# A change to a kernel

A Trainium2 kernel in Tile. Each change is traced through the code before it is run; then its result is given, and at the end why.

## The inputs

From the reference program:

~~~python
D_MODEL = 1024
BATCH = 1
SEQ = 1024
DEPTH = 2
CTX_LEN = 256
GRID_W = 64
D_MIX = D_MODEL
D_SSD = D_MIX // 2
SSD_HEAD_DIM = 64
SSD_HEADS = D_SSD // SSD_HEAD_DIM
SSD_GROUPS = 2
SSD_HPG = SSD_HEADS // SSD_GROUPS
SSD_STATE = 128
SSD_CONV = 3
SSD_CHUNK = 128
D_S5 = D_MIX - D_SSD
S5_CH = 16
S5_GROUPS = D_S5 // S5_CH
S5_STATE = 64
FFN_CONV = 3
D_FF = 2816
XBC_DIM = D_SSD + 2 * SSD_GROUPS * SSD_STATE
D_PROJ = D_SSD + XBC_DIM + 2 * SSD_HEADS + D_S5
NORM_EPS = 1e-6
kernel_name = 'hybrid_bidir_ssd_s5_flow_block'
~~~

The reference program's inputs, by name, type and shape:

~~~text
x: float32 [1, 1024, 1024]
c: float32 [1, 1024]
ctx: float32 [1, 256, 1024]
c_ctx: float32 [1024]
w_ada: float32 [2, 1024, 6144]
b_ada: float32 [2, 6144]
g_pre_mix: float32 [2, 1024]
g_post_mix: float32 [2, 1024]
g_pre_ffn: float32 [2, 1024]
g_post_ffn: float32 [2, 1024]
w_in: float32 [2, 1024, 2064]
ssd_conv_w: float32 [2, 3, 1024]
ssd_conv_b: float32 [2, 1024]
ssd_dt_bias: float32 [2, 2, 8]
ssd_a_log: float32 [2, 2, 8]
ssd_d: float32 [2, 8]
ssd_norm_g: float32 [2, 512]
s5_a_re: float32 [2, 2, 32, 64]
s5_a_im: float32 [2, 2, 32, 64]
s5_log_dt: float32 [2, 2, 32]
s5_b_re: float32 [2, 32, 64, 16]
s5_b_im: float32 [2, 32, 64, 16]
s5_c_re: float32 [2, 32, 16, 64]
s5_c_im: float32 [2, 32, 16, 64]
s5_d: float32 [2, 512]
s5_glu_w: float32 [2, 512, 512]
s5_glu_b: float32 [2, 512]
w_out: float32 [2, 1024, 1024]
ffn_w_up: float32 [2, 1024, 5632]
ffn_conv_w: float32 [2, 3, 5632]
ffn_conv_b: float32 [2, 5632]
ffn_w_down: float32 [2, 2816, 1024]
~~~

## The kernel

This version passes the check below. Parts that the changes do not touch are left out, as marked.

~~~python
import itertools
import math
from contextlib import ExitStack
import concourse.bass as bass
import concourse.tile as tile
from concourse import mybir
from concourse._compat import with_exitstack
F32 = mybir.dt.float32
F32R = mybir.dt.float32r
I32 = mybir.dt.int32
AF = mybir.ActivationFunctionType
OP = mybir.AluOpType
AX = mybir.AxisListType
P = 128
D = 1024
KT = D // P
SEQ = 1024
CTX = 256
TOK = SEQ + CTX
DEPTH = 2
NCH = TOK // P
NG = 32
GP = 16
# ... lines 24 to 27 left out
CA = TOK // 8 + GAP
# ... lines 29 to 34 left out
def dap(t, offset, dims):
    return bass.AP(tensor=t.tensor, offset=t.offset + offset, ap=[list(d) for d in dims])
class Queue:
    def __init__(self, kern, eng):
        self.kern, self.eng, self.last = kern, eng, None
    def __getattr__(self, name):
        f = getattr(self.eng, name)
        def call(*a, **k):
            i = f(*a, **k)
            if self.last is not None:
                self.kern.order(i, self.last)
            self.tail = i
            return i
        return call
class Ahead:
    def __init__(self, todo):
        self.todo, self.ready = list(todo), []
    def fetch(self):
        if self.todo:
            self.ready.append(self.todo.pop(0)())
    def __call__(self, fetch=True):
        if not self.ready:
            self.fetch()
        w = self.ready.pop(0)
        if fetch:
            self.fetch()
        return w
class Steps:
    def __init__(self, todo):
        self.todo, self.out, self.gen = list(todo), None, None
    def begin(self):
        self.out, self.gen = [], iter(())
        if self.todo:
            self.gen = self.todo.pop(0)(self.out)
            next(self.gen)
    def step(self):
        next(self.gen, None)
    def take(self):
        if self.out is None:
            self.begin()
        for _ in self.gen:
            pass
        out = self.out
        self.begin()
        return out
class Steps:
    def __init__(self, todo):
        self.todo, self.out, self.gen = list(todo), None, None
    def begin(self):
        self.out, self.gen = [], iter(())
        if self.todo:
            self.gen = self.todo.pop(0)(self.out)
            next(self.gen)
    def step(self):
        next(self.gen, None)
    def take(self):
        if self.out is None:
            self.begin()
        for _ in self.gen:
            pass
        out = self.out
        self.begin()
        return out
class Kern:
    def __init__(self, ctx, tc, I, out):
        self.ctx, self.tc, self.nc, self.I, self.out = ctx, tc, tc.nc, I, out
        self.dff = I["ffn_w_down"].shape[1]
        self.pe, self.sp = Queue(self, tc.nc.tensor), Queue(self, tc.nc.sync)
        self.bg, self.fg, self.late, self.flags, self.fgn, self.ytb = [], [], [], set(), 1, 2
        self.hold = None
        self.pause = False
    def pools(self):
        tc, ctx = self.tc, self.ctx
        self.const = ctx.enter_context(tc.tile_pool(name="const", bufs=1))
        self.par = ctx.enter_context(tc.tile_pool(name="par", bufs=2))
        self.tiny = ctx.enter_context(tc.tile_pool(name="tiny", bufs=1))
        self.wp = ctx.enter_context(tc.tile_pool(name="wp", bufs=2))
        self.act = ctx.enter_context(tc.tile_pool(name="act", bufs=1))
        self.units, self.unit_of = list(range(33)), {}
        self.psm = ctx.enter_context(tc.tile_pool(name="psm", bufs=4, space=bass.MemoryType.PSUM))
        self.pss = ctx.enter_context(tc.tile_pool(name="pss", bufs=4, space=bass.MemoryType.PSUM))
        self.dram = ctx.enter_context(tc.tile_pool(name="dram", bufs=1, space=bass.MemoryType.DRAM))
    def pool(self, name, bufs=1, **kw):
        return self.tc.tile_pool(name=name, bufs=bufs, reuse_waits="tile", **kw)
    def tick(self, n=1):
        for _ in range(n):
            late, self.late = self.late, []
            for k, f in late:
                if k:
                    self.late.append((k - 1, f))
                else:
                    f()
            for _ in range(self.fgn):
                while self.fg and next(self.fg[0], StopIteration) is StopIteration:
                    self.fg.pop(0)
            while self.bg and not self.pause:
                it = self.bg.pop(0)
                if next(it, StopIteration) is not StopIteration:
                    self.bg.append(it)
                    break
# ... lines 135 to 144 left out
    def flag(self, name, it):
        self.flags.add(name)
        def run():
            yield from it
            self.flags.discard(name)
        return run()
    def psum(self, name="ps"):
        return self.pss.tile([P, 512], F32, name=name, tag="ps")
# ... lines 153 to 169 left out
    def vexp(self, out, x, shape, pool=None):
# ... lines 171 to 186 left out
        s1, s2 = mk("ve_s1", I32), mk("ve_s2", I32)
# ... lines 188 to 190 left out
        v.tensor_scalar(s1, h, 127.0, 8388608.0, op0=OP.add, op1=OP.mult)
        v.tensor_scalar(s2, k, 127.0, 8388608.0, op0=OP.add, op1=OP.mult)
        v.scalar_tensor_tensor(q, q, 1.0, s1.bitcast(F32), op0=OP.add, op1=OP.mult)
        v.tensor_tensor(out, q, s2.bitcast(F32), op=OP.mult)
# ... lines 195 to 232 left out
    def s5_tables(self, l, pool, pa):
        nc, I = self.nc, self.I
        v = nc.vector
        lam = self.par.tile([P, 2, 3, 32], F32, name="lam", bufs=1)
        pw = pool.tile([P, 2, 9, 32], F32, name="pw")
# ... lines 238 to 240 left out
        if True:
            if True:
# ... lines 243 to 253 left out
                step = pa.tile([32, 2], F32, name="step")
# ... lines 255 to 298 left out
                fr = pa.tile([P, 2, 32], F32, name="fr")
# ... lines 300 to 320 left out
        T = dict(lam=lam, wt=self.dram.tile([P, GP, 2, 2, P], F32, name=f"wt{l}"),
                 ct=self.dram.tile([P, NG, 3 * P], F32, name=f"ct{l}"))
        self.T[l] = T
# ... lines 324 to 329 left out
    def s5_tabw(self, l, T, par, pool, engs, G=2, nb=2, lag=0):
        nc = self.nc
        pw, nC, bb, dcol = par
        def put(w, e, d):
            for i in range(0, G, 2):
                ps = self.psum()
                for g in range(2):
                    for j in range(2):
                        self.pe.transpose(ps[:, (2 * g + j) * P:(2 * g + j + 1) * P],
                                          w[j][:, i + g].rearrange("p k c -> p (k c)"), self.ident)
                ws = pool.tile([P, 2, 2 * P], F32, name="ws", bufs=3 if lag else 1)
                nc.scalar.copy(ws.rearrange("p g n -> p (g n)"), ps)
                g0 = G * e + i
                self.defer(1, lambda ws=ws, g0=g0: self.sp.dma_start(
                    T["wt"][:, g0:g0 + 2, d].rearrange("p g j n -> p g (j n)"), ws))
# ... lines 345 to 355 left out
    def s5_tabc(self, l, T, par, pool, engs, G=2, nb=2, lag=0):
        nc, v = self.nc, self.nc.vector
        pw, nC, bb, dcol = par
# ... lines 359 to 414 left out
        for _ in range(4 + 4 * lag):
# ... lines 416 to 419 left out
    def s5_inputs(self, T, X, ut, pool):
        nc = self.nc
        nxt = None
        for i in range(9):
            cur, nxt = nxt, []
            if i < 8:
# ... lines 426 to 428 left out
                for g in (2 * i, 2 * i + 1):
                    W = pool.tile([P, 2, 2, P], F32, name="tabW", bufs=3)
# ... lines 431 to 457 left out
        t = pool.tile([P, 2, 4, n], F32, name="sp")
# ... lines 459 to 492 left out
        tail = self.sp.tail
# ... lines 494 to 498 left out
    def s5_out(self, T, ut, xh, yd, pool, c0=0):
# ... lines 500 to 522 left out
            ps = self.psm.tile([P, 512], F32, name="mm")
# ... lines 524 to 538 left out
        nc, I, par = self.nc, self.I, self.par
        v = nc.vector
        pr = self.prs[l] = {}
        rows = par.tile([P, P], F32, name="rows", tag="rows", bufs=3)
        segs = [("b_ada", 48), ("g_pre_mix", 8), ("g_post_mix", 8), ("g_pre_ffn", 8), ("g_post_ffn", 8),
                ("ssd_conv_w", 24), ("ssd_conv_b", 8), ("s5_glu_b", 4), ("ssd_norm_g", 4)]
# ... lines 545 to 551 left out
        ps = self.psum()
# ... lines 553 to 557 left out
        nt = 2 * self.dff // P
        n = 2 * nt
        fc = par.tile([P, 4 * nt], F32, name="fcols")
        fr = [par.tile([P, P], F32, name="frows", tag="rows", bufs=3) for _ in range(2)]
# ... lines 562 to 587 left out
        ps = self.psum()
# ... lines 589 to 593 left out
    def ada(self, l, pr, blocks, n1, ahead, gap=0):
        nc, v = self.nc, self.nc.vector
        if "ada" not in pr:
            pr["ada"] = self.par.tile([P, 48, 2], F32, name="ada")
        w = self.I["w_ada"]
        nb = len(blocks)
        todo = [(i, k) for i in range(nb) for k in range(0, KT, n1)]
        raws, ps = {}, None
        for n in range(len(todo) + ahead):
            if n < len(todo):
                i, k = todo[n]
                if n1 == 1:
                    raw = self.unit(512).unsqueeze(1)
                else:
                    raw = self.wp.tile([P, n1, 512], F32, name="adaw", bufs=1)
# ... lines 609 to 611 left out
            if n >= ahead:
                i, k0 = todo[n - ahead]
                raw = raws.pop(n - ahead)
# ... lines 615 to 627 left out
        ps = self.psum()
# ... lines 629 to 632 left out
        v.tensor_tensor(b4(pr["ada"]), ps[:, :4 * m].rearrange("p (j i r) -> p i j r", j=4, r=2),
                        b4(pr["b_ada"].unsqueeze(2)).to_broadcast([P, nb, 4, 2]), op=OP.add)
    def modvec(self, pr, which, k0=0, k1=KT):
# ... lines 636 to 650 left out
    def split(self, src, nk, n=P, eng=None):
        nc = self.nc
        raw = self.wp.tile([P, KT * P], F32, name="raw")
        hi = self.wp.tile([P, KT * P], F32R, name="whi")
        lo = self.wp.tile([P, KT * P], F32R, name="wlo")
        m = nk * n
        self.sp.last = nc.sync.dma_start(raw[:, :m].rearrange("p (k n) -> p k n", n=n), src)
# ... lines 658 to 661 left out
    def mm3(self, ps, w, a, sl, first=True, last=True):
        mm = self.nc.tensor.matmul
        whi, wlo = w
        for k, (ahi, alo) in enumerate(a):
            mm(ps, whi[:, k], ahi[:, sl], start=first and k == 0, stop=False)
            mm(ps, whi[:, k], alo[:, sl], start=False, stop=False)
            i = mm(ps, wlo[:, k], ahi[:, sl], start=False, stop=last and k == len(a) - 1)
        self.pe.last = i
    def unit(self, n, dt=F32):
        i = self.units.pop(0)
        u = self.act.tile([P, UN], F32, name="unit", tag=f"unit{i}")[:, :n]
        self.unit_of[u.tensor.name] = i
        return u if dt is F32 else u.bitcast(dt)
    def free(self, *ts):
        for t in ts:
            u = self.unit_of.pop(t.tensor.name, None)
            if u is not None:
                self.units.append(u)
    def stats(self, xs, n, pool, bufs=3):
        nc, v = self.nc, self.nc.vector
        tmp = lambda name: pool.tile([P, n], F32, name=name, tag="nt", bufs=bufs)
        acc = tmp("sq")
# ... lines 684 to 688 left out
    def sqsum(self, acc, x, first, tmp):
        if first:
            self.nc.scalar.activation(acc, x, AF.Square)
        else:
            sq = tmp("sqk")
            self.nc.scalar.activation(sq, x, AF.Square)
            self.nc.vector.tensor_tensor(acc, acc, sq, op=OP.add)
    def rsums(self, acc, n, cnt):
        nt = n // P
        ps = self.psum()
# ... lines 699 to 703 left out
    def rms(self, acc, n, cnt):
        nt = n // P
# ... lines 706 to 714 left out
    def segs(self, t0, n):
        c = max(0, min(CTX - t0, n))
        return [(slice(a, b), r) for a, b, r in ((0, c, 1), (c, n, 0)) if a < b]
    def prenorm(self, xs, blk, R, A, B, out, pool, eng=None):
        for k in range(KT):
            out.append(self.split_act(self.normed(xs, k, blk, R, A, B, pool), blk[1], eng))
            yield
# ... lines 722 to 726 left out
    def affine(self, t, x, k, blk, R, A, B):
        t0, n, _ = blk
        self.nc.vector.tensor_tensor(t, x, R, op=OP.mult)
        for sl, r in self.segs(t0, n):
            self.nc.scalar.activation(t[:, sl], t[:, sl], AF.Identity, bias=B[:, k, r:r + 1], scale=A[:, k, r:r + 1])
    def halves(self, src, n, out, pool):
        h = n // 2
        v, g = self.nc.vector, self.nc.gpsimd
        lo, hi = slice(0, h), slice(h, n)
        out += [[] for _ in range(7)]
        for k in range(KT // 2):
            b1, b2 = src(k), src(k + 4)
            t12, t34 = self.unit(n), self.unit(n)
            t1, t2, t3, t4 = t12[:, lo], t12[:, hi], t34[:, lo], t34[:, hi]
            v.tensor_tensor(t1, b1[:, hi], b1[:, lo], op=OP.subtract)
            v.tensor_tensor(t3, b2[:, hi], b1[:, hi], op=OP.subtract)
            v.tensor_tensor(t2, b2[:, hi], t1, op=OP.subtract)
            v.tensor_tensor(t4, b2[:, lo], t2, op=OP.subtract)
            u = self.unit(n, F32R)
            self.nc.scalar.copy(u[:, lo], b1[:, lo])
            g.tensor_tensor(u[:, hi], b1[:, lo], u[:, lo].bitcast(F32), op=OP.subtract)
            out[0].append((u[:, lo], u[:, hi]))
            for t, eng, i, j in ((b2, v, 5, 6), (t12, g, 4, 1), (t34, v, 2, 3)):
                x, y = self.split_act(t, n, eng)
                out[i].append((x[:, lo], y[:, lo]))
                out[j].append((x[:, hi], y[:, hi]))
# ... lines 753 to 760 stand in the diff
        f = lambda t: t[:, :x.shape[1] * P].rearrange("p (k n) -> p k n", n=P)
        hi, lo = f(w[0]), f(w[1])
        self.nc.scalar.copy(hi, x)
        eng.tensor_tensor(lo, x, hi.bitcast(F32), op=OP.subtract)
        return hi, lo
    def left(self, src, out, pool):
        nc, v, g = self.nc, self.nc.vector, self.nc.gpsimd
# ... lines 768 to 774 stand in the diff
        s1, s2 = self.unit(m), self.unit(m)
        put = lambda x, eng: out.append(self.split_to(self.slot(pool), x.rearrange("p (k n) -> p k n", n=P), eng))
        yield
        g.tensor_tensor(s1, a21, a22, op=OP.add)
        put(a11, v)
        yield
        g.tensor_tensor(s2, s1, a11, op=OP.subtract)
        put(s2, v)
        yield
        g.tensor_tensor(a21, a11, a21, op=OP.subtract)
        put(a21, v)
        yield
        put(a22, g)
        yield
        put(s1, v)
        self.free(s1)
        yield
        g.tensor_tensor(s2, a12, s2, op=OP.subtract)
        put(a12, g)
        yield
        put(s2, g)
        self.free(s2)
    def seven(self, w, b, n, ra, rb):
        v = self.nc.vector
        lo, hi = slice(0, n // 2), slice(n // 2, n)
        def mul(i):
            ps = self.psm.tile([P, 512], F32, name="mm")[:, :n // 2]
            self.mm3(ps, w[i], b[i], slice(0, n // 2))
            return ps
        add = lambda o, ps, x: v.tensor_tensor(o, ps, x, op=OP.add)
        self.nc.scalar.copy(ra[:, lo], mul(0))
        yield
        add(ra[:, hi], mul(1), ra[:, lo])
        yield
        add(rb[:, hi], mul(2), ra[:, hi])
        yield
        add(rb[:, lo], mul(3), rb[:, hi])
        yield
        ps = mul(4)
        add(rb[:, hi], ps, rb[:, hi])
        add(ra[:, hi], ps, ra[:, hi])
        yield
        add(ra[:, lo], mul(5), ra[:, lo])
        yield
        add(ra[:, hi], mul(6), ra[:, hi])
        yield
    def split_act(self, t, n, eng=None, new=None):
        hi, lo = new or (self.unit(n, F32R), self.unit(n, F32R))
        self.nc.scalar.copy(hi, t)
        (eng or self.nc.vector).tensor_tensor(lo, t, hi.bitcast(F32), op=OP.subtract)
        return hi, lo
    def residual(self, blk, new):
        t0, n, _ = blk
# ... lines 828 to 832 left out
    def postnorm(self, xs, blk, G, pool, save, res=None, each=None):
        nc, v = self.nc, self.nc.vector
        t0, n, _ = blk
        R = yield from self.stats(xs, n, pool, self.nb)
        for k in range(KT):
            if res:
                xk = res[k]
            else:
                xk = pool.tile([P, n], F32, name="xk", tag="nt")
# ... lines 842 to 851 left out
    def load_block(self, blk, pool, copy):
        t0, n, _ = blk
        xt = pool.tile([P, KT, HB], F32, name="xt", tag="big", bufs=2)
        T = []
        for j in range(n // P):
            tok = t0 + j * P
            for h in range(2):
                t = self.unit(512)
                src = dap(self.I["ctx"], tok * D + 512 * h, [[D, P], [1, 512]]) if tok < CTX else \
# ... lines 861 to 875 left out
        t0, n, _ = blk
# ... lines 877 to 882 left out
            ps = self.psm.tile([P, 512], F32, name="mm")[:, :n]
# ... lines 884 to 886 left out
    def proj_first(self, ws, a):
        o = [[(t0, n, self.psm.tile([P, 512], F32, name="mm")[:, :n]) for t0, n in BLK0[0][2]] for _ in ws]
# ... lines 889 to 893 left out
        def it(pieces):
# ... lines 895 to 898 left out
    def proj_u(self, w, H, m, blocks, ut, pool):
# ... lines 900 to 907 left out
        def put():
            for g in range(8):
                self.sp.dma_start(dap(ut, (8 * m + g) * CA, [[NG * CA, CH], [CH * NG * CA, T8], [1, CA]]),
                                  ub[g * CH:(g + 1) * CH])
        self.defer(0, put)
    def split_dt(self, l):
        nc, g = self.nc, self.nc.gpsimd
        raw = self.wp.tile([P, KT, 16], F32, name="rawdt", tag="raw")
        self.sp.last = nc.sync.dma_start(raw, self.win(l, 1536, 16))
# ... lines 917 to 926 left out
        for _, t0, n, ps in self.proj(w, H, parts):
            h = t0 // HB
            self.nc.scalar.copy(dtT[64 * h:64 * h + 64, t0 - h * HB:t0 - h * HB + n], ps[:64])
    def proj_z(self, l, H, m, w, parts, xbc, pool, tanh=False):
        nc = self.nc
        for _, t0, n, ps in self.proj(w, H, parts):
# ... lines 933 to 962 left out
    def proj_conv(self, W, H, i, parts, xbc, pr, halo, pool, pp, src=None):
# ... lines 964 to 990 left out
    def ssd_pre(self, dtT, pr, cumr, keep, pool, S):
        nc, v = self.nc, self.nc.vector
        W = NCH * 16
# ... lines 994 to 1021 left out
        self.after = v.scalar_tensor_tensor(v3(dA), v3(dt), -1.0, pr["ea"][:, None, :].to_broadcast([P, NCH, 16]),
                               op0=OP.mult, op1=OP.mult)
        yield
        ps = self.psum()
# ... lines 1026 to 1033 left out
        ps = self.psum()
# ... lines 1035 to 1045 left out
        ps = self.psum()
# ... lines 1047 to 1062 left out
        ps = self.psum()
# ... lines 1064 to 1114 left out
    def ssd_loads(self, c, dr, xbc, out, pool):
# ... lines 1116 to 1119 left out
        if out:
            C["R"] = []
            for d in range(2):
                R = pool.tile([P, 8, P], F32, name="R", bufs=5)
# ... lines 1124 to 1129 left out
    def ssd_first(self, C, hf, S, xbc, dr, pool):
# ... lines 1131 to 1146 left out
        for d, hp in ((0, C["hf"]), (1, C["hb"])):
            R = C["R"][d]
# ... lines 1149 to 1165 left out
    def ssd_second(self, C, pr, yp, pool):
# ... lines 1167 to 1174 left out
        Y = pool.tile([P, 4, P], F32, name="Y", tag="yt", bufs=self.ytb)
        nc.gpsimd.tensor_tensor(Y, C["xf"], pr["dcol"].unsqueeze(2).to_broadcast([P, 4, P]), op=OP.mult)
        v.tensor_tensor(Y, v4(yd), Y, op=OP.add)
# ... lines 1178 to 1185 left out
    def ssd_norm(self, yp, tok, xbc, Y, blks, pr, pool):
# ... lines 1187 to 1191 left out
        R = yield from self.stats([yp[:, k] for k in range(4)], 2 * P, pool, 2)
        for b, (t0, n, _) in enumerate(blks):
# ... lines 1194 to 1196 left out
            sl = slice(a - tok, e - tok)
# ... lines 1198 to 1211 left out
    def s5_gate(self, W, G, GS, segs, pieces, Y, pr):
# ... lines 1213 to 1217 left out
                ps = self.psm.tile([P, 512], F32, name="mm")[:, :n]
# ... lines 1219 to 1227 left out
        self.free(*itertools.chain(*GS))
    def wout(self, W, blk, y, new, mt, place=None, done=None):
        nc = self.nc
        a = []
        for k in range(KT):
            a.append(self.split_act(y[k], blk[1], new=place and place(k)))
            self.free(y[k])
        for m in range(KT):
            w = W()
            out = new()
            mt.append(out)
            for o, n in blk[2]:
                ps = self.psm.tile([P, 512], F32, name="mm")[:, :n]
                self.mm3(ps, w, a, slice(o, o + n))
                nc.scalar.copy(out[:, o:o + n], ps)
            if done:
# ... lines 1244 to 1261 stand in the diff
                ft = s * nt + j
                w = self.split(dap(self.I["ffn_w_up"], l * D * F + ft * P, [[F, P], [P * F, KT], [1, P]]), KT, eng=nc.gpsimd if s or l else None)
                c = pool.tile([P, n], F32, name="fc", bufs=self.fcb)
                for o, m in pieces:
                    row = CTX if t0 + o < CTX else 64
                    ps = self.psm.tile([P, 512], F32, name="mm")[:, :m]
                    self.mm3(ps, w, h2, slice(o, o + m))
                    cp = c[:, o:o + m]
                    nc.scalar.activation(cp, ps, AF.Identity, bias=f[3][:, ft:ft + 1], scale=f[1][:, ft:ft + 1])
# ... lines 1271 to 1274 left out
                    v.scalar_tensor_tensor(cr[:, :, :row - 1], pv[:, :, 1:], f[2][:, ft:ft + 1], cr[:, :, :row - 1],
                                           op0=OP.mult, op1=OP.add)
                half.append(c)
                self.tick()
            nc.scalar.activation(half[0], half[0], AF.Silu)
            v.tensor_tensor(half[0], half[0], half[1], op=OP.mult)
            g = pool.tile([P, 2, n], F32R, name="g", bufs=gsz + 1)
            nc.scalar.copy(g[:, 0], half[0])
            v.tensor_tensor(g[:, 1], half[0], g[:, 0].bitcast(F32), op=OP.subtract)
# ... lines 1284 to 1295 stand in the diff
                if gi == 0:
                    acc.append(new())
                self.tick()
                for o, c in pieces:
                    ps = self.psm.tile([P, 512], F32, name="mm")[:, :c]
                    self.mm3(ps, w, [G[j] for j in grp], slice(o, o + c))
                    if gi == 0:
# ... lines 1303 to 1318 stand in the diff
            for s in range(2):
                ft = s * nt + j
                c = pool.tile([P, n], F32, name="fc", bufs=2)
                nc.scalar.activation(c, r[s], AF.Identity, bias=f[3][:, ft:ft + 1], scale=f[1][:, ft:ft + 1])
                half.append(c)
            yield
            for s in range(2):
                ft = s * nt + j
# ... lines 1327 to 1332 left out
                    nc.scalar.activation(half[0], half[0], AF.Silu)
                yield
            v.tensor_tensor(half[0], half[0], half[1], op=OP.mult)
            yield
            g = pool.tile([P, 2, n], F32R, name="g", bufs=gsz + 1)
            nc.scalar.copy(g[:, 0], half[0])
            yield
            v.tensor_tensor(g[:, 1], half[0], g[:, 0].bitcast(F32), op=OP.subtract)
            out += [g[:, 0], g[:, 1]]
# ... lines 1342 to 1348 stand in the diff
                if i in (2, 5):
                    self.tick()
            for _ in post:
# ... lines 1352 to 1359 stand in the diff
            if gi + 1 == ng:
                self.free(*itertools.chain(*itertools.chain(*B)))
                for _ in post:
                    pass
            for m in range(KT):
                if gi + 1 == ng:
                    next(tail, None)
                if m % 2 == 0:
                    raw = self.wp.tile([P, KT * P], F32, name="raw")[:, :len(grp) * 2 * P]
                    raw = raw.rearrange("p (k n) -> p k n", n=2 * P)
                    self.sp.last = nc.sync.dma_start(raw, dap(self.I["ffn_w_down"], (l * self.dff + grp[0] * P) * D + m * P,
                                                              [[D, P], [P * D, len(grp)], [1, 2 * P]]))
                    w = self.wp.tile([P, 2, 4 * P], F32R, name="wd", tag="whi")
                    w = w[:, 0], w[:, 1]
                else:
                    w = self.unit(4 * P, F32R), self.unit(4 * P, F32R)
                wu = w
                w = self.split_to(w, raw[:, :, m % 2 * P:m % 2 * P + P], v if m < 3 or gi + 1 == ng and m % 2 else nc.gpsimd)
                next(post, None)
# ... lines 1379 to 1392 stand in the diff
        return acc
    def mods(self, l, cbs, which, par=False, gap=0):
        if par:
            yield from self.params(l, self.sp)
        yield from self.ada(l, self.prs[l], cbs, 2, 1, gap)
        for w in which:
            self.modvec(self.prs[l], w)
    def chain(self, l, blk, mt, out, pool, res=None):
        pr = self.prs[l]
        A, B = pr["A2"], pr["ada"][:, 24:32]
        tmp = lambda name: pool.tile([P, blk[1]], F32, name=name, tag="nt", bufs=self.nb)
        R = None
        def each(k):
            nonlocal R
            R = R or tmp("sq")
            self.sqsum(R, mt[k], k == 0, tmp)
        if l == DEPTH - 1:
            yield from self.postnorm(mt, blk, pr["G1"], pool, True, res, each)
            yield from self.rms(R, blk[1], D)
        else:
            yield from self.postnorm(mt, blk, pr["G1"], pool, True, res)
            R = yield from self.stats(mt, blk[1], pool, self.nb)
        if l == DEPTH - 1:
# ... lines 1416 to 1434 stand in the diff
        yield from self.rms(R[1], n, D)
        for k in range(KT):
# ... lines 1437 to 1443 stand in the diff
        t0, n, _ = blk
        v = self.nc.vector
        tmp = lambda name: pool.tile([P, 4, P], F32, name=name, tag="nt")
        yield from self.rms(R, n, D)
        for j in range(n // P):
            t = slice(j * P, (j + 1) * P)
            for h in range(2):
                ks = slice(4 * h, 4 * h + 4)
                x, xk = tmp("xs"), tmp("xk")
                self.sp.dma_start(x, md[:, ks, t])
                self.sp.dma_start(xk, self.xd[:, ks, t0 + j * P:t0 + (j + 1) * P])
                yield
                v.tensor_tensor(x, x, R[:, None, t].to_broadcast([P, 4, P]), op=OP.mult)
                for k in range(4):
                    v.scalar_tensor_tensor(x[:, k], x[:, k], G[:, 4 * h + k, 0:1], xk[:, k], op0=OP.mult, op1=OP.add)
# ... lines 1459 to 1466 left out
    def last_out(self, blk, R, G, pool):
        t0, n, _ = blk
        nc, v = self.nc, self.nc.vector
        res, rows, ps, xs = [], {}, {}, []
# ... lines 1471 to 1476 left out
        def tail():
# ... lines 1478 to 1492 left out
        def done(m, x):
            self.sqsum(R, x, m == 0, lambda name: pool.tile([P, n], F32, name=name, tag="nt"))
            nc.scalar.activation(x, x, AF.Copy, scale=G[:, m, 0:1])
            xs.append(x)
            if m == 6:
                keep(0, self.psum)
        def finish():
            keep(1, lambda: self.psm.tile([P, 512], F32, name="mm"))
            yield
            rs = self.rsums(R, n, D)
            for h in range(2):
                for j in range(n // P):
                    ob = rows[j, h]
                    v.scalar_tensor_tensor(ob, ps[j, h], rs[:, j:j + 1], ob, op0=OP.mult, op1=OP.add)
                    self.sp.dma_start(dap(self.out, (t0 - CTX + j * P) * D + h * 512, [[D, P], [1, 512]]), ob)
# ... lines 1508 to 1521 stand in the diff
    def layer(self, l, H):
        nc, dr = self.nc, self.dram
        pr = self.prs[l]
        last = l == DEPTH - 1
        g = nc.gpsimd
        blks = BLK1 if last else BLK0
        yd = dr.tile([512, T8, CA], F32, name=f"yd{l}")
        xh = dr.tile([GP, 2, P, 2, CA], F32, name=f"xh{l}")
# ... lines 1530 to 1534 left out
        pz = [(0, CTX, HB - CTX)] + p1 if last else p0 + p1
        halo = self.par.tile([P, 8, 2], F32, name="halo")
        lefts, es = ExitStack(), ExitStack()
# ... lines 1538 to 1540 left out
        W = Ahead([tile_(4 + i) for i in range(0 if l else 3, 4)] +
# ... lines 1542 to 1546 left out
        with self.inp0 if l == 0 else ExitStack() as es0:
# ... lines 1548 to 1557 left out
            T = self.T[l]
# ... lines 1559 to 1583 left out
        X = px.tile([P, 2, 32, CA + 1], F32, name="X")
        with self.pool(f"inb{l}", side="right") as pool:
            conv = lambda i, p, pp=None: self.proj_conv(W, H, i, p, xbc, pr, halo, pool, pp)
            with self.pool(f"si{l}") as pu:
                it = self.s5_inputs(T, X, ut, pu)
# ... lines 1589 to 1606 left out
            post = lefts.enter_context(self.pool(f"sp{l}"))
# ... lines 1608 to 1639 left out
        Y, mt = [[None] * KT for _ in range(2)], []
# ... lines 1641 to 1645 left out
        def work():
# ... lines 1647 to 1652 left out
            segs = [blks[0][2], [(0, blks[1][1])]]
# ... lines 1654 to 1656 left out
            G, GS = [[], []], [[], []]
# ... lines 1658 to 1690 left out
        bg = work()
        def fill(it, n):
            for _ in range(n):
                next(it, None)
# ... lines 1695 to 1698 left out
        for t in range(NCH + 2):
# ... lines 1700 to 1716 left out
            if t == 8:
                bg = itertools.chain(bg, self.wout(W, blks[0], Y[0], lambda: self.unit(blks[0][1]), mt))
            n = (4,4,5,5,5,5,5,3,2,2,2,2)[t]
            fill(bg, n // 2)
            for i in old:
                next(i, None)
            fill(bg, n - n // 2)
            if t > 6:
                self.tick(1)
        for i in norms:
            fill(i, 5)
        fill(bg, 100)
        rights.close()
        while self.bg:
            self.tick()
        self.nb = 3
        pn = es.enter_context(self.pool(f"n{l}", self.nb))
# ... lines 1734 to 1767 stand in the diff
            fill(ch, 3)
            if last and i < 5:
                LW.step()
# ... lines 1771 to 1812 stand in the diff
        fs.close()
        return H
    def run(self):
        nc, tc = self.nc, self.tc
        self.pools()
        self.consts()
        self.xd = self.dram.tile([P, KT, TOK], F32, name="xd")
        self.prs = [None] * 2
        self.T = [None] * 2
        H = [[], []]
        v, g = nc.vector, nc.gpsimd
        self.keep0 = self.open_keep(0)
        self.tabs = ExitStack()
        pt = self.tabs.enter_context(self.pool("tp0", side="right"))
        def run(it):
# ... lines 1828 to 1834 left out
        with self.pool("r0", side="right") as pool, self.pool("nr0", 3, side="right") as p2, self.pool("s5a0") as pa:
# ... lines 1836 to 1841 left out
            ada = [self.ada(0, pr[0], range(h, 4, 2), 1, 16) for h in range(2)]
            ws = []
# ... lines 1844 to 1862 left out
            R = run(st)
            run(ada[0])
            self.modvec(pr[0], "A1", 0, 4)
            pn = self.prenorm(xt, BLK0[0], R, pr[0]["A1"], pr[0]["ada"], H[0], p2, g)
# ... lines 1867 to 1885 left out
            R = run(st)
            tp = run(tb)
# ... lines 1888 to 1891 left out
        self.tab = ExitStack()
# ... lines 1893 to 1898 left out
        self.fg = [self.flag("tabs", tabs())]
        self.bg = [self.mods(0, range(4, 12), ("G1", "A2", "G2"), False, 1)]
        for l in range(DEPTH):
            H = self.layer(l, H)
# ... lines 1903 to 1911 left out
def kernel(**inputs):
# ... lines 1913 to 1924 left out
    for i, (shape, dtype) in enumerate(_OUTS):
        dt = _mybir.dt.from_np(_np.dtype(dtype))
        outs.append(nc.dram_tensor(f"out_{i}_dram", shape, dt, kind="ExternalOutput").ap())
# ... lines 1928 to 1931 left out
~~~

## The check

Each version is built for the chip and then run in the instruction-level simulator with its race detector on. The run must end, and the outputs must be finite and agree with the reference within bounds. A version can fail by a data race, a semaphore race, a deadlock, NaN or inf, wrong values, a read of memory that it has not written, or a refusal by the build. The simulator fills memory that was never written with NaN and refuses most reads of bytes that still belong to an earlier tile. Tile gives a tile its slot at its first write; tiles of one tag take their slots in the order in which the code first writes them, while other ready work may be reordered; a deadlock over slots is found when the kernel is built.

## Change 1, to the kernel above

~~~diff
--- before.py
+++ after.py
@@ -753,8 +753,8 @@
             self.free(t12, t34)
             yield
     def slot(self, pool):
-        i, self.ring = self.ring, (self.ring + 1) % 7
-        w = pool.tile([P, 2, 4 * P], F32R, name="ws", bufs=5) if i < 5 else \
+        i, self.ring = self.ring, (self.ring + 1) % (self.nsw + 2)
+        w = pool.tile([P, 2, 4 * P], F32R, name="ws", bufs=self.nsw) if i < self.nsw else \
             self.wp.tile([P, 2, 4 * P], F32R, name="ws", tag="wlo")
         return w[:, 0], w[:, 1]
     def split_to(self, w, x, eng):
@@ -768,7 +768,7 @@
         m = 4 * P
         raw = {}
         for i in (2, 3, 0, 1):
-            raw[i] = pool.tile([P, m], F32, name="rw", bufs=6)
+            raw[i] = pool.tile([P, m], F32, name="rw", bufs=self.nrw)
             self.sp.last = nc.sync.dma_start(raw[i].rearrange("p (k n) -> p k n", n=P),
                                              src(i // 2)[:, i % 2 * 4:i % 2 * 4 + 4])
         a11, a12, a21, a22 = [raw[i] for i in range(4)]
@@ -1244,18 +1244,15 @@
                 done(m, out)
             yield
         self.free(*itertools.chain(*a))
-    def ffn(self, l, blk, h2, new, pr, pool, ng):
+    def ffn(self, l, blk, h2, new, pr, pool, ng, before, tail, done, W):
         nc, v = self.nc, self.nc.vector
         t0, n, pieces = blk
         nt = self.dff // P
         F = 2 * self.dff
         f = pr["ffn"]
-        gsz = -(-nt // ng)
-        groups, j = [], 0
-        for i in range(ng):
-            e = j + (nt - j) // (ng - i)
-            groups.append(list(range(j, e)))
-            j = e
+        cuts = [nt * i // ng for i in range(ng + 1)]
+        groups = [list(range(*c)) for c in zip(cuts, cuts[1:])]
+        gsz = max(len(x) for x in groups)
         def up_tile(j):
             half = []
             for s in range(2):
@@ -1284,12 +1281,13 @@
             return g[:, 0], g[:, 1]
         G, acc = {}, []
         for gi, grp in enumerate(groups):
-            for j in grp:
+            if gi + 1 == ng:
+                before()
+            for j in grp + (groups[gi + 1][:1] if gi + 1 < ng else []):
                 if j not in G:
                     G[j] = up_tile(j)
-            if gi + 1 < ng:
-                j = groups[gi + 1][0]
-                G[j] = up_tile(j)
+            if gi + 1 == ng:
+                self.free(*itertools.chain(*h2))
             for m in range(KT):
                 w = self.split(dap(self.I["ffn_w_down"], (l * self.dff + grp[0] * P) * D + m * P,
                                    [[D, P], [P * D, len(grp)], [1, P]]), len(grp), eng=nc.gpsimd)
@@ -1303,16 +1301,21 @@
                         nc.scalar.copy(acc[m][:, o:o + c], ps)
                     else:
                         v.tensor_tensor(acc[m][:, o:o + c], ps, acc[m][:, o:o + c], op=OP.add)
-        self.free(*itertools.chain(*h2))
-        return acc
-    def ffn_halves(self, l, blk, B, W, new, pr, pool, ng, tail, done=None):
+                if gi + 1 == ng:
+                    done(m, acc[m])
+                    next(tail, None)
+                    if m >= KT - 3:
+                        W.step()
+        for _ in tail:
+            pass
+    def ffn_halves(self, l, blk, B, W, new, pr, pool, pw, ng, before, tail, done):
         nc, v = self.nc, self.nc.vector
-        t0, n, _ = blk
+        t0, n, pieces = blk
         nt = self.dff // P
         f = pr["ffn"]
-        gsz = -(-nt // ng)
         cuts = [nt * i // ng for i in range(ng + 1)]
         groups = [list(range(*c)) for c in zip(cuts, cuts[1:])]
+        gsz = max(len(x) for x in groups)
         post = iter(())
         def gate(j, r, out):
             half = []
@@ -1342,7 +1345,7 @@
         def up(j):
             nonlocal post
             w = W.take()
-            r = [pool.tile([P, n], F32, name=f"fr{s}", bufs=2) for s in range(2)]
+            r = [pw.tile([P, n], F32, name=f"fr{s}", bufs=self.nfr) for s in range(2)]
             for i, _ in enumerate(self.seven(w, B, n, *r)):
                 W.step()
                 next(post, None)
@@ -1352,8 +1355,13 @@
                 pass
             G[j] = []
             post = gate(j, r, G[j])
+            if self.nfr == 1:
+                for _ in range(3):
+                    next(post)
         G, acc = {}, []
         for gi, grp in enumerate(groups):
+            if gi + 1 == ng:
+                before()
             for j in grp + groups[gi + 1][:1] if gi + 1 < ng else grp:
                 if j not in G:
                     up(j)
@@ -1379,14 +1387,15 @@
                 if gi == 0:
                     acc.append(new())
                 self.tick()
-                ps = self.psm.tile([P, 512], F32, name="mm")[:, :n]
-                self.mm3(ps, w, [G[j] for j in grp], slice(0, n))
+                for o, c in pieces:
+                    ps = self.psm.tile([P, 512], F32, name="mm")[:, :c]
+                    self.mm3(ps, w, [G[j] for j in grp], slice(o, o + c))
+                    if gi == 0:
+                        nc.scalar.copy(acc[m][:, o:o + c], ps)
+                    else:
+                        v.tensor_tensor(acc[m][:, o:o + c], ps, acc[m][:, o:o + c], op=OP.add)
                 self.free(*wu)
-                if gi == 0:
-                    nc.scalar.copy(acc[m], ps)
-                else:
-                    v.tensor_tensor(acc[m], ps, acc[m], op=OP.add)
-                if gi + 1 == ng and done:
+                if gi + 1 == ng:
                     done(m, acc[m])
         for _ in tail:
             pass
@@ -1416,19 +1425,19 @@
             yield from self.halves(lambda k: self.normed(mt, k, blk, R, A, B, pool), blk[1], out, pool)
         else:
             yield from self.prenorm(mt, blk, R, A, B, out, pool)
-    def stream(self, l, blk, md, R, hd, pool):
-        pr = self.prs[l]
+    def stream(self, blk, md, R, G, A, B, hd, pool):
         t0, n, _ = blk
         v = self.nc.vector
         tmp = lambda name: pool.tile([P, n], F32, name=name, tag="nt")
         yield from self.rms(R[0], n, D)
         for k in range(KT):
             x, xk = tmp("xs"), tmp("xk")
-            self.sp.dma_start(x, md[k])
+            self.sp.dma_start(x, md[:, k])
             self.sp.dma_start(xk, self.xd[:, k, t0:t0 + n])
             yield
             v.tensor_tensor(x, x, R[0], op=OP.mult)
-            v.scalar_tensor_tensor(x, x, pr["G1"][:, k, 0:1], xk, op0=OP.mult, op1=OP.add)
+            for sl, r in self.segs(t0, n):
+                v.scalar_tensor_tensor(x[:, sl], x[:, sl], G[:, k, r:r + 1], xk[:, sl], op0=OP.mult, op1=OP.add)
             self.sp.dma_start(self.xd[:, k, t0:t0 + n], x)
             yield
             self.sqsum(R[1], x, k == 0, tmp)
@@ -1437,7 +1446,7 @@
             x = tmp("xs")
             self.sp.dma_start(x, self.xd[:, k, t0:t0 + n])
             yield
-            self.affine(x, x, k, blk, R[1], pr["A2"], pr["ada"][:, 24:32])
+            self.affine(x, x, k, blk, R[1], A, B)
             self.sp.dma_start(hd[k], x)
             yield
     def stream_out(self, blk, md, R, G, pool):
@@ -1508,14 +1517,14 @@
             yield
         return tail(), done, finish()
     def s5_setup(self, l, side, engs):
-        pt = self.stack.enter_context(self.pool(f"tp{l}", side=side))
-        with self.pool(f"s5a{l}", side=side) as pa:
-            tp = yield from self.s5_tables(l, pt, pa)
-        with self.pool(f"tab{l}", side=side) as pb:
-            yield from self.s5_tabw(l, self.T[l], tp, pb, engs)
-            for _ in range(4):
-                yield
-            yield from self.s5_tabc(l, self.T[l], tp, pb, engs)
+        with self.pool(f"tp{l}", side=side) as pt:
+            with self.pool(f"s5a{l}", side=side) as pa:
+                tp = yield from self.s5_tables(l, pt, pa)
+            with self.pool(f"tab{l}", side=side) as pb:
+                yield from self.s5_tabw(l, self.T[l], tp, pb, engs)
+                for _ in range(4):
+                    yield
+                yield from self.s5_tabc(l, self.T[l], tp, pb, engs)
     def open_keep(self, l):
         es = ExitStack()
         return es, es.enter_context(self.pool(f"keep{l}", side="right"))
@@ -1734,34 +1743,38 @@
         pm = es.enter_context(self.pool(f"m{l}", 8))
         new = lambda: pm.tile([P, blks[0][1]], F32, name="acc")
         mt1, H2 = [], [[], []]
-        fs, place, done = ExitStack(), None, None
+        n1 = blks[1][1]
+        fs, place = ExitStack(), None
+        pg = fs.enter_context(self.pool(f"f{l}", 2)) if last else None
+        pw = pg
+        nt, F = self.dff // P, 2 * self.dff
+        self.ring, self.nsw, self.nrw, self.nfr = (0, 5, 6, 2) if last else (0, 3, 4, 1)
+        md = [self.dram.tile([P, KT, n1], F32, name=f"md{l}{b}") for b in range(2)]
+        hd = [[self.dram.tile([P, n1], F32, name=f"h{l}{b}{k}") for k in range(KT)] for b in range(2)]
         if last:
-            pg = fs.enter_context(self.pool(f"f{l}", 2))
-            self.ring = 0
-            nt, F = self.dff // P, 2 * self.dff
-            up = lambda j: lambda out: self.left(lambda s: dap(self.I["ffn_w_up"], l * D * F + (s * nt + j) * P,
-                                                               [[F, P], [P * F, KT], [1, P]]), out, pg)
-            md = [self.dram.tile([P, KT, blks[1][1]], F32, name=f"md{b}") for b in range(2)]
-            hd = [self.dram.tile([P, blks[1][1]], F32, name=f"h{k}") for k in range(KT)]
             R = self.wp.tile([P, 2, 512], F32, name="R", tag="adaw", bufs=1)
-            def away(d):
-                def done(m, x):
-                    self.sqsum(R[:, 0], x, m == 0, lambda name: pn.tile([P, 512], F32, name=name, tag="nt"))
-                    self.sp.dma_start(d[:, m], x)
-                return done
-            done = away(md[0])
-            LW = Steps([up(j) for j in range(nt)] * 2)
+            R = R[:, 0], R[:, 1]
+        else:
+            R = [pn.tile([P, n1], F32, name=f"R{i}", bufs=1) for i in range(2)]
+        up = lambda j: lambda out: self.left(lambda s: dap(self.I["ffn_w_up"], l * D * F + (s * nt + j) * P,
+                                                           [[F, P], [P * F, KT], [1, P]]), out, pw)
+        LW = Steps([up(j) for j in range(nt)] * (2 if last else 1))
+        def away(d):
+            def done(m, x):
+                self.sqsum(R[0], x, m == 0, lambda name: pn.tile([P, n1], F32, name=name, tag="nt"))
+                self.sp.dma_start(d[:, m], x)
+            return done
+        if last:
             LW.begin()
             def place(k):
-                n = blks[1][1]
                 if k < 4:
-                    g = pg.tile([P, 2, n], F32R, name="g", bufs=4)
-                    return g[:, 0], g[:, 1]
+                    x = pg.tile([P, 2, n1], F32R, name="g", bufs=4)
+                    return x[:, 0], x[:, 1]
                 if k < 6:
-                    return [pg.tile([P, n], F32R, name="fa", tag=f"fr{s}", bufs=2) for s in range(2)]
-                return [pg.tile([P, n], F32R, name="fa", tag=t, bufs=b) for t, b in ((("fc", 2),) * 2, (("rw", 6),) * 2)[k - 6]]
+                    return [pg.tile([P, n1], F32R, name="fa", tag=f"fr{s}", bufs=2) for s in range(2)]
+                return [pg.tile([P, n1], F32R, name="fa", tag=t, bufs=b) for t, b in ((("fc", 2),) * 2, (("rw", 6),) * 2)[k - 6]]
         res = self.residual(blks[0], lambda: self.unit(blks[0][1]))
-        it = self.wout(W, blks[1], Y[1], new, mt1, place, done)
+        it = self.wout(W, blks[1], Y[1], new, mt1, place, away(md[0]))
         ch = self.chain(l, blks[0], mt, H2[0], pn, res)
         for i in range(7):
             fill(it, 1)
@@ -1771,42 +1784,47 @@
         for i in (it, ch):
             fill(i, 100)
         self.before = es
-        self.stack = fs
         if not last:
             pg = fs.enter_context(self.pool(f"f{l}", 2))
+            self.bg += [self.flag("A1", self.mods(1, range(4), ("A1",), True)),
+                        self.flag("s5", self.s5_setup(1, "right", itertools.repeat(g)))]
         self.fgn = 1 if last else 2
-        self.fg = [self.stream(l, blks[1], [md[0][:, k] for k in range(KT)], (R[:, 0], R[:, 1]), hd, pn) if last else
-                   self.chain(l, blks[1], mt1, H2[1], pn)]
-        if not last:
-            self.bg += [self.flag("A1", self.mods(1, range(4), ("A1",), True)),
-                        self.s5_setup(1, "right", itertools.repeat(g))]
-        self.fcb = 3
-        def load(k):
-            t = pn.tile([P, blks[1][1]], F32, name="hk", tag="nt")
-            self.sp.dma_start(t, hd[k])
-            return t
+        self.fg = [self.stream(blks[1], md[0], R, pr["G1"], pr["A2"], pr["ada"][:, 24:32], hd[0], pn)]
+        self.fcb = 2
         H = [[], []]
-        def finish(b, acc):
-            blk = blks[b]
+        def load(b):
+            def f(k):
+                t = pn.tile([P, n1], F32, name="hk", tag="nt")
+                self.sp.dma_start(t, hd[b][k])
+                return t
+            return f
+        def before():
+            nonlocal pw
+            while self.fg or "s5" in self.flags or "A1" in self.flags:
+                self.tick()
+            if pw is None:
+                pw = fs.enter_context(self.pool(f"g{l}"))
+                LW.begin()
+        def first_next():
+            for k in range(KT):
+                H[0].append(self.split_act(load(1)(k), n1, g if k % 2 else nc.vector))
+                yield
+        def finish(acc, blk):
             yield from self.postnorm(acc, blk, pr["G2"], pn, True)
             R = yield from self.stats(acc, blk[1], pn)
-            yield from self.prenorm(acc, blk, R, self.prs[1]["A1"], self.prs[1]["ada"], H[b], pn)
-        for b, blk in enumerate(blks):
-            if last:
-                lt, done, fin = (self.halves(load, blk[1], H2[1], pn), away(md[1]), None) if b == 0 else \
-                    self.last_out(blk, R[:, 0], pr["G2"], pn)
-                acc = self.ffn_halves(l, blk, H2[b], LW, new, pr, pg, 8, lt, done)
-            else:
-                acc = self.ffn(l, blk, H2[b], new, pr, pg, 5)
-            if not last:
-                while "A1" in self.flags:
-                    self.tick()
-                if b == 0:
-                    self.bg.append(self.mods(1, range(4, 12), ("G1", "A2", "G2")))
-            if last:
-                self.fg.append(fin or self.stream_out(blk, md[1], R[:, 0], pr["G2"], pn))
-            else:
-                self.fg.append(finish(b, acc))
+            yield from self.prenorm(acc, blk, R, self.prs[1]["A1"], self.prs[1]["ada"], H[1], pn)
+        tail = self.halves(load(0), n1, H2[1], pn)
+        if last:
+            self.ffn_halves(l, blks[0], H2[0], LW, new, pr, pg, pw, 8, before, tail, away(md[1]))
+            self.fg.append(self.stream_out(blks[0], md[1], R[0], pr["G2"], pn))
+            tail, done, fin = self.last_out(blks[1], R[0], pr["G2"], pn)
+        else:
+            self.ffn(l, blks[0], H2[0], new, pr, pg, 8, before, tail, away(md[1]), LW)
+            self.bg.append(self.mods(1, range(4, 12), ("G1", "A2", "G2")))
+            self.fg.append(self.stream(blks[0], md[1], R, pr["G2"], self.prs[1]["A1"], self.prs[1]["ada"], hd[1], pn))
+            tail, done = first_next(), lambda m, x: None
+        acc = self.ffn_halves(l, blks[1], H2[1], LW, new, pr, pg, pw, 8, before, tail, done)
+        self.fg.append(fin if last else finish(acc, blks[1]))
         while self.bg or last and self.fg:
             self.tick()
         self.flush()
~~~

### Trace

1. Diff inventory, in order.
   - `slot`: ring length `nsw + 2`, tag `ws` with `nsw` buffers, the rest in `wp` tag `wlo`.
   - `left`: tag `rw` takes `nrw` buffers.
   - `ffn`: new cuts, `before`/`tail`/`done`/`W`, and an earlier free of `h2`.
   - `ffn_halves`: `fr0`/`fr1` move to `pw` with `nfr` buffers, three `next(post)` when `nfr == 1`, `before`, and the down product split by `pieces`.
   - `stream`: takes G, A, B, and applies G per segment.
   - `s5_setup`: `tp` becomes a scoped pool.
   - `layer`: `md`, `hd`, `R` for both layers. Layer 0 gets (nsw, nrw, nfr) = (3, 4, 1), pool `g0` opens in `before`, and block 1 goes through `ffn_halves`.

2. `stream`. For layer 1 t0 ≥ 256, so `segs` gives one slice with r = 0, as before. For layer 0, G1, A2, G2 and the layer-1 `A1` must exist. `before` loops until "A1" leaves the flags, and the second stream is created after `ffn` returns. Each `hd[b][k]` is written by `self.sp.dma_start(hd[k], x)` before `load(b)`, because `before` also drains `self.fg`. For the layer-1 `A1` and for `hd`, closed by that loop; the layer-0 G1, A2 and G2 exist already after the earlier `while self.bg: self.tick()` in `layer`.

3. `R` in layer 0. First write: `sqsum(R[0], x, m == 0, ...)` in `wout`. The second use, `away(md[1])`, runs in the last group after `before()` has drained the stream that reads R. Bytes are written before each read.

4. `s5_setup`. Does anything outlive `tp`? `s5_tables` stores `lam` in `par`, with `wt` and `ct` in DRAM. The tuple `tp` is used only by `s5_tabw` and `s5_tabc`, both inside the `with`. `g0` opens after "s5" is discarded.

5. `ffn` groups. nt = 22, ng = 8: cuts 0,2,5,8,11,13,16,19,22, so gsz = 3 and `g` has 4 buffers. A group holds at most 3 + 1 tiles. `fc` at 2 buffers holds the two halves, consumed before the next tile. Sound.

6. `nfr = 1`. Do the reads of r finish in code before the next write? `gate` yields once after the two activations and, as its printed lines suggest, once per s in the second loop, so three `next(post)` pass them. The tap lines are left out, so this rests on the printed yields.

7. Space in layer 0 (n1 = 640, taken from HB): n 12800, m 20480, f 25600, g 25600, sum 84480 bytes. The same tags in layer 1 at 512: 6144 + 16384 + 61440 = 83968. That is 512 bytes more; const, par and tiny are not printed in full, so the absolute total cannot be formed.

8. Weight slots with `nsw = 3`. One `left` makes seven pairs, yet the ring has 5 places: indices 0 to 2 in `ws`, 3 and 4 in `wlo`. Number the puts p = 0.. (j = 0 makes 0–6, j = 1 makes 7–13).
   - `ws` takes 0,1,2,5,6,7,10,11,12.
   - `wlo` takes 3,4,8,9,13.
   - So put p needs put p − 5 consumed.

   The three `W.step()` in `ffn` make p = 0,1,2, all in `ws`. `W.take()` then emits 3 to 6. Puts 5 and 6 need `mul(0)` and `mul(1)` of the same tile, emitted just afterwards. Those matmuls read only pairs 0 and 1, so they can run first. No cycle here.

9. Does the prefetch stay equally free? In `up(j)`, `take` begins `left(j+1)`. `seven` yields seven times, and each runs `W.step()`, so all seven puts of j+1 are emitted, and `self.free(s1)` and `self.free(s2)` run, before `up(j)` ends. Put 13 (pair 6 of j+1) goes to `wlo`, whose two slots hold puts 8 and 9, pairs 1 and 2 of j+1. Pair 1 is read only by `mul(1)` of `up(j+1)`. In steady state the same holds: the last two puts of a prefetched tile wait for the first two products of the next `up`. For the tile prefetched by a group's last `up`, that next `up` comes after the group's down loop.

10. Can the down loop run meanwhile? Units: 33 in all. `halves` leaves per k one `u` plus three split pairs, 7, so 28 are held by B until the last group. Five are free at the down loop. `free` appends and `unit` pops from the front, so the list is [p, q, r, s1', s2'], with the prefetched tile's two last.
    - m = 1: `self.unit(4 * P, F32R)` twice takes p, q; `self.free(*wu)` appends them.
    - m = 3: takes r, s1'.
    - m = 5: takes s2', p.

    s1' is safe: its put of pair 4 needs only pair 6 of the current tile, consumed by its `mul(6)`. s2' is not. Its old tile is read by `put(s2, g)`, the blocked last put. Unit tags have one slot, so the m = 5 weight write waits for that put.

11. Closing the chain. The m = 5 product needs that weight. Its PSUM tile is `name="mm"` in `psm`; the next `up`'s `mul(0)` and `mul(1)` take tiles of the same tag, written later in the code. Tiles of one tag are first written in code order, so `mul(1)` cannot pass m = 5. Hence: m = 5 weight → s2' release → pair-6 put → `wlo` slot of pair 1 → `mul(1)` of the next `up` → `mm` order → m = 5 product → m = 5 weight. Could a different free list avoid it? Fewer than five free units only brings s2' forward; more than five is impossible with 28 held. No printed background work takes units here: `mods` calls `ada` with n1 = 2, which uses `wp`, and `stream` uses `pn`. The cycle stands.

12. Layer 1 for contrast: nsw = 5 gives 7 places, so pair 6 of the prefetched tile needs only pair 6 of the current one, read by the `mul(6)` already emitted. The cycle belongs to layer 0's five places.

13. Remaining: the down product by `pieces` writes c ≤ 512 columns into one bank, within the one-bank limit the Trainium skill gives for a matmul output. `first_next` runs after B is freed. Neither adds a fault.

14. Weighing. The space question stays open but small. The slot cycle arises in the first group of layer 0's `ffn_halves` whatever the order of other ready work. Forecast: the build finds a deadlock over slots.

Verdict before the run: it deadlocks (chance of passing: 17 in 100).

### Result

The version deadlocked.

~~~text
DeadlockException: Deadlock detected!
Tile unit_14490 (needed by I-14492, InstTensorCopy from kernel.py::763) is waiting for a slot of tag 'unit6' of pool 'act' (bufs=1); all of that tag's slots are held by unit_14117.
Tile ws_14243 (needed by I-14244, InstTensorCopy from kernel.py::763) is waiting for a slot of tag 'ws' (without tag= or offset=, a tile's tag is its name) of pool 'g0' (bufs=3); all of that tag's slots are held by ws_14135, ws_14154, ws_14225.
Tile rw_14590 (needed by I-14591, InstDMACopy from kernel.py::772) is waiting for a slot of tag 'rw' (without tag= or offset=, a tile's tag is its name) of pool 'g0' (bufs=4); all of that tag's slots are held by rw_14114, rw_14584, rw_14586, rw_14588.
Tile ws_14611 (needed by I-14612, InstTensorCopy from kernel.py::763) is waiting for a slot of tag 'wlo' of pool 'wp' (bufs=2); all of that tag's slots are held by ws_14174, ws_14207.
Tile raw_15133 (needed by I-15134, InstDMACopy from kernel.py::1378) is waiting for a slot of tag 'raw' (without tag= or offset=, a tile's tag is its name) of pool 'wp' (bufs=2); all of that tag's slots are held by raw_14458, raw_15069.
Tile adaw_14533 (needed by I-14534, InstDMACopy from kernel.py::43) is waiting for a slot of tag 'adaw' (without tag= or offset=, a tile's tag is its name) of pool 'wp' (bufs=1); all of that tag's slots are held by adaw_14501.
If the tiles on a line above must be live at the same time, raise bufs= for their tag or give some of them another tag.
  line 1946, in kernel: with _tile.TileContext(nc) as tc:
~~~

## Trying a fix

Steps 8 to 11 found it. unit_14490, a down weight, wants unit6, held by unit_14117, likely s2 of the prefetched tile. Its last put is behind ws_14243, which needs a slot among ws_14135, ws_14154 and ws_14225. The prefetch must stop at nsw + 2 puts.

~~~diff
--- before.py
+++ after.py
@@ -1348,5 +1348,6 @@
             r = [pw.tile([P, n], F32, name=f"fr{s}", bufs=self.nfr) for s in range(2)]
             for i, _ in enumerate(self.seven(w, B, n, *r)):
-                W.step()
+                if i < self.nsw + 2:
+                    W.step()
                 next(post, None)
                 if i in (2, 5):
~~~

In layer 0 five puts are emitted ahead, and each needs only a pair of the current tile. s2 stays off the free list until take(), so four units, all releasable, serve the down weights. take() then emits puts 5 and 6 just before mul(0) and mul(1). Layer 1 keeps seven steps, and no bytes are added. The space total and a later fault in layer 0 remain open risks. Chance of passing: 66 in 100.

The patched version passed the check.

The run confirms that the deadlock is gone and that the bytes fit; it does not show the patched version on a chip. This cures the fault. Given up in layer 0: puts 5 and 6 are no longer emitted during the previous tile's products. "The prefetch must stop at nsw + 2 puts" is too strong: a put past that count waits for the next `up`, but the cycle also needs s2's unit to be reused by a down weight before that `up`. "likely s2" stays a reading of the ids.

## Why change 1 failed

The rule that decides it comes from the settings of the check: one tag's tiles are first written in code order, so a put that waits for a reader later in the code holds up the later tiles of its tag, and also the reuse of the buffers that it reads. Before the change only layer 1 used the ring, and its seven places covered the seven pairs of a tile, so a prefetched pair waited only for a product already emitted.

On a chip. The build stops while the instructions are being ordered, so no program exists and nothing reaches a chip.

The trace in hindsight. The forecast was right. Steps 9 and 10 decided it: the last two puts of a prefetched tile wait for the next `up`, while s2's unit passes to an odd-m down weight.

Step 11 has the right cycle but is false in "pair-6 put → `wlo` slot of pair 1": for the tile that hangs, j = 3 counted from 0, pair 6 is put 27 and pair 1 is put 22, both 2 mod 5, so tag `ws`. The put blocked first is put 26, pair 5, behind put 21, pair 0. Its "mm" edge is likely: the message names no PSUM tile.

The unit that waits is likely an m = 5 weight, as step 10 said. Step 6 rested on left-out tap lines, step 7 on HB, also left out. The patched version keeps these buffer counts and passes, which settles both doubts.

To carry over. When a prefetch ring is made shorter than the items one step makes, check which puts wait for readers later in the code, and whether a buffer already freed behind such a put is reused before those readers.
